# A change to a kernel

A Trainium2 kernel in raw Bass. Each change is traced through the code before it is run; then its result is given, and at the end why.

## The inputs

From the reference program:

~~~python
D_MODEL = 1024
BATCH = 1
SEQ = 512
DEPTH = 2
CTX_LEN = 256
GRID_W = 64
DEEPNORM_ALPHA = (2.0 * DEPTH) ** 0.25
DEEPNORM_BETA = (8.0 * DEPTH) ** -0.25
LN_EPS = 1e-6
SSD_HEAD_DIM = 64
D_SSD = D_MODEL
SSD_HEADS = D_SSD // SSD_HEAD_DIM
SSD_GROUPS = 4
SSD_HPG = SSD_HEADS // SSD_GROUPS
SSD_STATE = 128
SSD_CHUNK = 128
CONV_W = 5
CONV_CH = D_SSD + 2 * SSD_GROUPS * SSD_STATE
POOL_GROUPS = 4
POOL_CH = D_MODEL // 8
POOL_WINDOWS = (2, 4, 8, 16)
POOL_OUT = D_MODEL // POOL_GROUPS
PEER_HEADS = 8
N_KEYS = 128
N_EXPERTS = N_KEYS * N_KEYS
PEER_TOPK = 16
PEER_QDIM = 256
D_HALF = PEER_QDIM // 2
PEER_BLOCK = 128
COL_B = D_SSD
COL_C = COL_B + SSD_GROUPS * SSD_STATE
COL_DTF = COL_C + SSD_GROUPS * SSD_STATE
COL_DTB = COL_DTF + SSD_HEADS
SCAN_COLS = COL_DTB + SSD_HEADS
COL_Z = SCAN_COLS
COL_POOL = COL_Z + D_SSD
COL_GP = COL_POOL + POOL_GROUPS * POOL_CH
COL_GS = COL_GP + D_MODEL
W_IN_COLS = COL_GS + D_MODEL
~~~

The reference program's inputs, by name, type and shape:

~~~text
x: float32 [1, 512, 1024]
c: float32 [1, 1024]
ctx: float32 [1, 256, 1024]
c_ctx: float32 [1024]
w_mod: float32 [2, 1024, 6144]
b_mod: float32 [2, 6144]
w_in: float32 [2, 1024, 5664]
conv_w: float32 [2, 5, 2048]
conv_b: float32 [2, 2048]
a_log: float32 [2, 2, 16]
dt_bias: float32 [2, 2, 16]
d_skip: float32 [2, 16]
ssd_norm_g: float32 [2, 1024]
w_ssd_out: float32 [2, 1024, 1024]
pool_w: float32 [2, 4, 128, 256]
pool_scale: float32 [2, 1024]
w_o: float32 [2, 1024, 1024]
ln_g: float32 [2, 2, 1024]
ln_b: float32 [2, 2, 1024]
w_q: float32 [2, 1024, 2048]
sub_keys: float32 [2, 8, 2, 128, 128]
u_tab: float32 [2, 16384, 1024]
v_tab: float32 [2, 16384, 1024]
~~~

## The kernel

This version passes the check below. Parts that the changes do not touch are left out, as marked.

~~~python
from contextlib import ExitStack
import numpy as np
import concourse.bass as bass
from concourse import mybir
F32 = mybir.dt.float32
U32 = mybir.dt.uint32
F32R = mybir.dt.float32r
ALU = mybir.AluOpType
ACT = mybir.ActivationFunctionType
AX_X = mybir.AxisListType.X
LATENT, CONTEXT = 0, 1
P = 128
D = 1024
KT = D // P
DEPTH = 2
SEQ, CTX_LEN, GRID_W = 512, 256, 64
ALPHA = (2.0 * DEPTH) ** 0.25
EPS = 1e-6
HEADS, HEAD_DIM, GROUPS = 16, 64, 4
HPG = HEADS // GROUPS
GW = HPG * HEAD_DIM
CONV_W = 5
SCAN_TILES = 16
X_TILES, B_TILES = 8, 4
POOL_WINDOWS = (2, 4, 8, 16)
PEER_HEADS, N_KEYS, TOPK = 8, 128, 16
# ... lines 27 to 30 left out
WIDE = 256
PC_CONV, PC_BIAS, PC_SCALE, PC_NORM, PC_N = 0, 80, 96, 104, 112
# ... lines 33 to 36 left out
WIDE_SLOTS = 3
# ... lines 38 to 42 left out
RING = 8
NJ = 2
QUAD = P // NJ
RANKS = 16 // NJ
PAD = 8
NEG = -3.0e38
A_HT, A_XTOK, A_BT, A_CT, A_BTOK, A_ZS, A_HIN, A_SCR, A_ROWS = 0, 4096, 8192, 10240, 12288, 14336, 18432, 24576, 32000
A_TMP = A_HIN + 4096
# ... lines 51 to 55 left out
HALF = SEQ // 2
class Bag:
    pass
class Signal:
    def __init__(self, k, name):
        self.sem = k.ctx.enter_context(k.nc.semaphore(name))
        self.base = 0
    def at(self, n):
        return self.base + n
    def advance(self, n):
        self.base += n
def setup(nc, ctx, io):
    k = Bag()
    k.nc, k.ctx, k.io, k.wide_plan, k.wide_next = nc, ctx, io, [], 0
    k.used_up = 0
    k.free, k.place, k.sig, k.pre = SBUF_FREE, {}, {}, {}
# ... lines 72 to 82 left out
    k.gates = alias("pooled_gates", [P, 8, SEQ], "wide_high", dt=F32)
    k.rows = alias("norm_rows", [P, 2, D], "wide_high", NJ * D, dt=F32)
    k.ident = sb("identity", [P, P])
# ... lines 86 to 92 left out
    k.hfin = sb("final_states", [P, 2, D])
    k.arena = sb("arena", [P, ARENA])
# ... lines 95 to 101 left out
    k.ps = ctx.enter_context(nc.psum_tensor("banks", [P, 8, BANK], F32))
# ... lines 103 to 106 left out
    k.mod_used = Signal(k, "mod_used")
# ... lines 108 to 111 left out
    k.mod_parts = Signal(k, "mod_parts")
# ... lines 113 to 128 left out
    k.turn_copied = Signal(k, "turn_copied")
# ... lines 130 to 134 left out
    k.dt_vec = Signal(k, "dt_vec")
    k.dt_act = Signal(k, "dt_act")
    k.cum_ready = Signal(k, "cum_ready")
    k.xs_ready = Signal(k, "xs_ready")
    k.state_ready = Signal(k, "state_ready")
    k.state_added = Signal(k, "state_added")
# ... lines 141 to 157 left out
    k.mixed_ready = Signal(k, "mixed_ready")
    k.gp_proj = Signal(k, "gp_proj")
    k.gp_sig = Signal(k, "gp_sig")
    k.yp_proj = Signal(k, "yp_proj")
# ... lines 162 to 175 left out
    for name in ("top_ready", "soft_done", "picked", "matched", "chosen", "spread", "idx_ready", "gate_copied",
                 "masks_ready", "dots", "lhs_ready", "slot_free", "acc_ready", "acc_read", "copy_proj", "copy_ready"):
        k.sig[name] = Signal(k, name)
    (k.top_ready, k.soft_done, k.picked, k.matched, k.chosen, k.spread, k.idx_ready, k.gate_copied, k.masks_ready,
     k.dots, k.lhs_ready, k.slot_free, k.acc_ready, k.acc_read, k.copy_proj, k.copy_ready) = k.sig.values()
    k.stored = Signal(k, "stored")
    k.decay_ready = Signal(k, "decay_ready")
    k.cum_turned = Signal(k, "cum_turned")
    k.cum_moved = Signal(k, "cum_moved")
    k.cum_kept = Signal(k, "cum_kept")
    k.sums_landed = [Signal(k, f"sums_landed{i}") for i in range(4)]
    k.dt_parts = Signal(k, "dt_parts")
    k.dt_moved = Signal(k, "dt_moved")
    for name in ("turn", "h", "proj", "evac", "pad", "conv", "out"):
        k.pre[name] = Signal(k, "pre_" + name)
# ... lines 191 to 196 stand in the diff
    k.half_h = Signal(k, "half_h")
    k.half_proj = Signal(k, "half_proj")
    k.half_out = Signal(k, "half_out")
    k.half_kept = [Signal(k, f"half_kept{i}") for i in range(2)]
    k.pooled = Signal(k, "pooled")
    k.part_ready = Signal(k, "part_ready")
    k.part_kept = [Signal(k, f"part_kept{i}") for i in range(2)]
    k.wide_landed = [Signal(k, f"wide_landed{i}") for i in range(WIDE_SLOTS)]
# ... lines 205 to 207 left out
    out, at = [], 0
# ... lines 209 to 213 left out
def bc(ap, shape):
    return ap.unsqueeze(2).to_broadcast(shape)
def load_wides(k, sp, upto):
    upto = min(upto, len(k.wide_plan))
    while k.wide_next < upto:
        n = k.wide_next
        layer, block = k.wide_plan[n]
        if n >= WIDE_SLOTS:
            sp.wait_ge(k.wide_used.sem, n - WIDE_SLOTS + 1)
        sp.dma_start(k.wide[:, n % WIDE_SLOTS].rearrange("p t c -> p (t c)"),
                     k.io["wide"][layer, block]).then_inc(k.wide_landed[n % WIDE_SLOTS].sem, 16)
        k.wide_next += 1
def round_wides(k, act, last):
    while k.next_round <= last:
        n = k.next_round
        act.wait_ge(k.wide_landed[n % WIDE_SLOTS].sem, 16 * (n // WIDE_SLOTS + 1))
# ... lines 230 to 235 left out
def cut_wides(k, engine, last, unit=None):
# ... lines 237 to 253 left out
def finish_used(k, pe):
    if k.used_up:
        pe.drain().then_inc(k.wide_used.sem, k.used_up)
        k.used_up = 0
def keep_busy(k, bank, count):
    for _ in range(count):
        k.nc.tensor.matmul(k.ps[:, bank, 0:P], k.ident[:], k.ident[:], start=True, stop=True)
# ... lines 261 to 271 left out
        last = nc.tensor.matmul(out, ll, rh, start=False, stop=(kt == KT - 1))
# ... lines 273 to 281 left out
def modulate(k, act, v, T, at=0):
# ... lines 283 to 293 left out
def modulate_rest(k, dve, v, low, T, at=0):
# ... lines 295 to 306 left out
def stage_mods(k):
    nc, io = k.nc, k.io
# ... lines 309 to 312 left out
    mods = more_mods(k, 0, 0, brow, parts, 0, 1, n_blk)
    with nc.Block() as block:
        @block.sync
        def _(sp):
# ... lines 317 to 331 left out
        def _(act):
# ... lines 333 to 338 left out
        def _(pool):
# ... lines 340 to 343 left out
        def _(pe):
# ... lines 345 to 355 left out
def more_mods(k, layer, first, rows, parts, w0, rounds, per, alone=False):
    nc, io = k.nc, k.io
    ready0, used0, bias0, kept0 = k.mod_ready.base, k.mod_used.base, k.mod_bias.base, k.mod_kept.base
    parts0, moved0 = k.mod_parts.base, k.mod_moved.base
    parts = parts.rearrange("p (a c) -> p a c", a=2)
    span, count = per * WIDE, rounds * per
    bank = (lambda i: 7) if alone else (lambda i: 6 + i % 2)
    def load(sp, r):
        cut = slice(first * WIDE + r * span, first * WIDE + (r + 1) * span)
        if r:
            sp.wait_ge(k.mod_kept.sem, kept0 + 16 * r)
        sp.dma_start(rows[0:1, 0:span], io["b_mod"][0:1, layer, cut]).then_inc(k.mod_bias.sem, 16)
    def keep(sp, r):
        cut = slice(first * WIDE + r * span, first * WIDE + (r + 1) * span)
        sp.wait_ge(k.mod_used.sem, used0 + (r + 1) * per)
        sp.dma_start(io["mods"][layer, :, cut], rows[0:2, 0:span]).then_inc(k.mod_kept.sem, 16)
    def multiply(pe, i):
        if i < count:
            n = w0 + i
            pe.wait_ge(k.wide_landed[n % WIDE_SLOTS].sem, 16 * (n // WIDE_SLOTS + 1))
            if i >= 2 and not alone:
                pe.wait_ge(k.mod_used.sem, used0 + i - 1)
            for kt in range(KT):
                q = kt % 4
                last = nc.tensor.matmul(k.ps[32 * q:32 * q + 32, bank(i), 0:WIDE], k.csil[:, kt],
                                        k.wide[:, n % WIDE_SLOTS, kt], start=(kt < 4), stop=(kt >= 4))
                signal_used(k, last)
            last.then_inc(k.mod_parts.sem, 1)
            k.used_up += 1
        if i >= 1 and not alone:
            combine(pe, i - 1)
# ... lines 387 to 396 left out
    def take(act, i):
        move(act, i)
        if i >= 1:
            copy_out(act, i - 1)
# ... lines 401 to 413 left out
    m.load, m.keep, m.multiply, m.take, m.done, m.count = load, keep, multiply, take, done, count
# ... lines 415 to 423 left out
    (_, xtok, BT, CT, Btok, zs, hin, scr, pcols, hrow, wdt, modc, dts) = carve(
        k, 8 * 512, 4 * D, 4 * 512, 4 * 512, 4 * 512, 4 * D, 6 * D, A_ROWS - A_SCR, PC_N, HR_N, KT * 32, 16, 4 * 288)
    r = lambda ap, n: ap.rearrange("p (a b) -> p a b", a=n)
    v.xtok, v.BT, v.CT, v.Btok, v.zs = (r(xtok, 4), r(BT, 4), r(CT, 4), r(Btok, 4), r(zs, 4))
    v.hraw = r(k.arena[:, A_TMP:A_TMP + 2 * SEQ], 2)
    v.hin = hin.rearrange("p (d c e) -> p d c e", d=2, c=3)
    v.pcols, v.hrow, v.wdt, v.modc = pcols, hrow, r(wdt, KT), r(modc, 2)
    v.scr = scr
    v.raw_hin = hin
    v.dt, v.dta, v.e32, v.eac, v.dte, v.tmp32 = (r(dts[:, i * 128:(i + 1) * 128], 4) for i in range(6))
    v.cum = r(dts[:, 768:768 + 256], 4)
    v.ctot = r(dts[:, 1024:1024 + 128], 4)
# ... lines 436 to 439 left out
def stage_project(k, layer, stream, w0, full, kept=0):
    nc, io = k.nc, k.io
    T = SEQ if stream == 0 else CTX_LEN
    NT, tb = T // P, (2 if stream == 0 else 0)
# ... lines 444 to 448 left out
    mods = io["mods"][layer, stream]
# ... lines 450 to 456 left out
    decay = decay_steps(k, v, NT, 4)
# ... lines 458 to 463 left out
    with nc.Block() as block:
        @block.sync
        def _(sp):
            sp.dma_start(v.modc, mods[0:2 * D].rearrange("(a t p) -> p a t", a=2, p=P),
                         allow_slow_non_contiguous=True).then_inc(k.cols_loaded.sem, 16)
            sp.dma_start(v.pcols, io["pcols"][layer]).then_inc(k.loaded.sem, 16)
# ... lines 470 to 484 left out
        def _(pe):
            turn_tokens(k, pe, NT, tb)
            def turn(m):
                src = sx_or_bt(m)
# ... lines 489 to 535 left out
        def _(act):
# ... lines 537 to 584 left out
        def _(dve):
# ... lines 586 to 635 left out
def decay_steps(k, v, NT, bank):
# ... lines 637 to 651 left out
    def steps(dve):
        dve.wait_ge(k.dt_act.sem, act0 + 1)
        nc.vector.scalar_tensor_tensor(dt, dt, 0.0, v.tmp32[:, nt], ALU.max, ALU.add)
        dve.drain()
        ea = v.hrow[:, HR_ALOG:HR_ALOG + 32].unsqueeze(1).to_broadcast([P, NT, 32])
        nc.vector.scalar_tensor_tensor(v.dta[:, nt], dt, -1.0, ea, ALU.mult, ALU.mult).then_inc(k.dt_vec.sem, 1)
    def sums(pe):
        pe.wait_ge(k.dt_vec.sem, vec0 + 2)
        for t in range(NT):
            for d in range(2):
                nc.tensor.matmul(k.ps[:, bank, t * 64 + d * 16:t * 64 + d * 16 + 16], k.tri[:, d],
                                 v.dta[:, t, d * 16:d * 16 + 16], start=True, stop=True)
            last = nc.tensor.matmul(k.ps[:, bank, t * 64 + 32:t * 64 + 64], k.ones[:], v.dta[:, t],
                                    start=True, stop=True)
        last.then_inc(k.cum_ready.sem, 1)
    def rests(dve):
        dve.wait_ge(k.cum_ready.sem, cum0 + 1)
        nc.vector.tensor_copy(v.cum[:, nt], k.ps[:, bank, 0:NT * 64].rearrange("p (t c) -> p t c", c=64))
        dve.drain()
        nc.vector.tensor_tensor(v.e32[:, nt], v.cum[:, nt, 32:64], v.cum[:, nt, 0:32], ALU.subtract) \
            .then_inc(k.dt_vec.sem, 1)
# ... lines 673 to 677 left out
    def weights(dve):
        dve.wait_ge(k.dt_act.sem, act0 + 2)
        nc.vector.tensor_tensor(v.dte[:, nt], v.tmp32[:, nt], dt, ALU.mult)
    s = Bag()
    s.biased, s.logs, s.steps, s.sums, s.rests, s.decays, s.weights = biased, logs, steps, sums, rests, decays, weights
# ... lines 683 to 686 left out
def stage_states(k, layer, stream, w0=None, rows=True, mod_layer=0, first=0, count=0):
    nc, io = k.nc, k.io
    T = SEQ if stream == 0 else CTX_LEN
    NT = T // P
    v = mixer_views(k)
    xs = v.scr[:, 0:2 * D].rearrange("p (a b) -> p a b", a=2)
    hsum = v.scr[:, 2 * D:3 * D]
    ctx = stream == 1
    cum_rows = v.scr[0:32, 3 * D + 512:3 * D + 512 + T].rearrange("p (t c) -> p t c", t=NT)
    kept0 = k.cum_kept.base
    steps = [(d, t, o) for d in range(2)
             for o, t in enumerate(range(NT) if d == 0 else reversed(range(NT)))
             if ctx or o < NT - 1]
    mods = more_mods(k, mod_layer, first, k.gates[:].rearrange("p a c -> p (a c)"), v.scr[:, 3 * D:3 * D + 512], w0, 1, count) if count else None
    each = 3 if ctx else 1
    row0 = [x.base for x in k.sums_landed]
    with nc.Block() as block:
        @block.sync
        def _(sp):
            if mods:
                mods.load(sp, 0)
            if rows:
                sp.wait_ge(k.cum_moved.sem, k.cum_moved.at(1))
                sp.dma_start(io["cum"].rearrange("t r c -> r t c")[:, 0:NT], cum_rows).then_inc(k.cum_kept.sem, 16)
            if mods:
                load_wides(k, sp, w0 + 2 + WIDE_SLOTS)
            if rows:
                sp.wait_ge(k.cum_kept.sem, kept0 + 16)
# ... lines 715 to 720 left out
        def _(dve):
            heads = lambda ap: ap.rearrange("p (h e) -> p h e", h=HEADS)
            def scale_x(n):
                d, t, _ = steps[n]
                if n >= 2:
                    dve.wait_ge(k.state_ready.sem, k.state_ready.at(n - 1))
                nc.vector.tensor_tensor(heads(xs[:, n % 2]), heads(v.xtok[:, t]),
                                        bc(v.dte[:, t, d * 16:d * 16 + 16], [P, HEADS, HEAD_DIM]), ALU.mult) \
                    .then_inc(k.xs_ready.sem, 1)
            scale_x(0)
            for n, (d, t, o) in enumerate(steps):
# ... lines 732 to 735 left out
                src = (k.hfin[:, d] if not ctx else None) if o == 0 else v.hin[:, d, o - 1]
# ... lines 737 to 740 left out
                dve.wait_ge(k.state_ready.sem, k.state_ready.at(n + 1))
                st = k.ps[:, 2 + 2 * (n % 2):4 + 2 * (n % 2)].rearrange("p a b -> p (a b)")
# ... lines 743 to 746 left out
                last.then_inc(k.state_added.sem, 1)
                dve.drain()
        @block.scalar
        def _(act):
            if rows:
                act.wait_ge(k.cum_turned.sem, k.cum_turned.at(1))
                nc.scalar.copy(cum_rows, k.ps[0:32, 0, 0:T].rearrange("p (t c) -> p t c", t=NT)).then_inc(k.cum_moved.sem, 1)
# ... lines 754 to 762 left out
        def _(pe):
            if rows:
                for t in range(NT):
                    last = nc.tensor.transpose(k.ps[0:32, 0, t * P:(t + 1) * P], v.cum[:, t, 0:32], k.ident[:])
                last.then_inc(k.cum_turned.sem, 1)
            for i in range(2 if mods else 0):
                mods.multiply(pe, i)
            for n, (d, t, o) in enumerate(steps):
                pe.wait_ge(k.xs_ready.sem, k.xs_ready.at(n + 1))
                if n >= 2:
                    pe.wait_ge(k.state_added.sem, k.state_added.at(n - 1))
# ... lines 774 to 777 left out
                last.then_inc(k.state_ready.sem, 1)
                for i in range(2 + each * n, 2 + each * (n + 1) if n < len(steps) - 1 else mods.count + 1) if mods else ():
                    mods.multiply(pe, i)
            if rows and mods:
                pe.wait_ge(k.mod_used.sem, k.mod_used.at(-1))
# ... lines 783 to 797 left out
def load_sums(k, sp, v, n, t, d, g):
    h0 = d * 16 + g * HPG
    sp.dma_start(sum_rows(v)[:, n % 4].rearrange("p h c -> p (h c)"),
                 k.io["cum"][t, h0:h0 + HPG].rearrange("h c -> (h c)").unsqueeze(0).to_broadcast([P, HPG * P])) \
        .then_inc(k.sums_landed[n % 4].sem, 16)
def unit_decays(k, act, v, n, t, d, g, row0):
    act.wait_ge(k.sums_landed[n % 4].sem, row0[n % 4] + 16 * (n // 4 + 1))
    tile = decay_tiles(v)[n % 4]
    for h in range(HPG):
        col = d * 16 + g * HPG + h
        last = k.nc.scalar.activation(tile[:, h], sum_rows(v)[:, n % 4, h], ACT.Relu, bias=v.cum[:, t, col:col + 1],
                                      scale=-1.0)
    last.then_inc(k.seg_ready.sem, 1)
    act.drain()
    k.nc.scalar.activation(tile, tile, ACT.Exp, scale=-1.0).then_inc(k.decay_ready.sem, 1)
def products_bc(k, v, t, bank):
    for gg in range(GROUPS):
# ... lines 815 to 821 stand in the diff
    ctx = stream == 1
    v = mixer_views(k)
    s = v.scr
    cbm = s[:, 0:1024].rearrange("p (d c) -> p d c", d=2)
    cum_rows, m_buf = sum_rows(v), decay_tiles(v)
    xd = k.arena[:, A_HT:A_HT + 4 * D].rearrange("p (a d c) -> p a d c", a=2, d=2)
    ysum = s[:, 1024:1024 + D]
    ytmp = s[:, 2048:2048 + D]
    sq = s[:, 7168:7168 + 256]
    ss = v.e32[:, :, 0:GROUPS]
    heads = lambda ap: ap.rearrange("p (h e) -> p h e", h=HEADS)
    units = [(t, d, g) for t in range(NT) for d in range(2) for g in range(GROUPS)]
# ... lines 834 to 837 left out
    row0 = [x.base for x in k.sums_landed]
    gates = k.gates[:].rearrange("p a c -> p (a c)")
    mods = more_mods(k, mod_layer, first, gates[:, 4096 - count * WIDE:4096], k.arena[:, A_BTOK:A_BTOK + 512],
                     w0, 1, count, alone=True)
    turns = {4 * i: i for i in range(count)}
    turns[len(units) - 1] = count
    with nc.Block() as block:
        @block.gpsimd
        def _(pool):
            def scale_x(t):
                if t >= 2:
                    pool.wait_ge(k.y_ready.sem, k.y_ready.at(t - 1))
                for dd in range(2):
                    pool.tensor_tensor(heads(xd[:, t % 2, dd]), heads(v.xtok[:, t]),
                                       bc(v.dt[:, t, dd * 16:dd * 16 + 16], [P, HEADS, HEAD_DIM]), ALU.mult) \
                        .then_inc(k.xd_ready.sem, 1)
# ... lines 854 to 856 left out
        def _(sp):
# ... lines 858 to 868 left out
        def _(pe):
            def intra(n):
# ... lines 871 to 881 left out
                last.then_inc(k.y_ready.sem if g == GROUPS - 1 and d == 1 else k.group_summed.sem, 1)
# ... lines 883 to 912 left out
        def _(act):
# ... lines 914 to 939 left out
        def _(dve):
# ... lines 941 to 945 left out
            def mask(t, d):
                if d == 0:
                    dve.wait_ge(k.cb_ready.sem, k.cb_ready.at(t + 1))
                last = nc.vector.tensor_tensor(cbm[:, d].rearrange("p (g c) -> p g c", g=GROUPS),
                                               k.ps[:, CB].rearrange("p (g c) -> p g c", g=GROUPS),
                                               k.tri[:, d].unsqueeze(1).to_broadcast([P, GROUPS, P]), ALU.mult)
# ... lines 952 to 954 left out
            def add_inter(t, d):
                if (t, d) in inters:
                    i = inters.index((t, d))
                    dve.wait_ge(k.inter_ready.sem, k.inter_ready.at(i + 1))
                    dve.drain()
                    nc.vector.tensor_tensor(heads(ytmp), heads(k.ps[:, INT:INT + 2].rearrange("p a b -> p (a b)")),
                                            bc(v.eac[:, t, d * 16:d * 16 + 16], [P, HEADS, HEAD_DIM]), ALU.mult) \
                        .then_inc(k.inter_read.sem, 1)
# ... lines 963 to 968 stand in the diff
            for n, (t, d, g) in enumerate(units):
                if (d, g) == (0, 1) and t >= 1:
                    add_y(t - 1)
                dve.wait_ge(k.decay_ready.sem, k.decay_ready.at(n + 1))
                nc.vector.tensor_tensor(m_buf[n % 4], m_buf[n % 4],
                                        cbm[:, d, g * P:(g + 1) * P].unsqueeze(1).to_broadcast([P, HPG, P]),
                                        ALU.mult).then_inc(k.m_ready.sem, 1)
# ... lines 976 to 1032 left out
def stage_merge(k, layer, stream, w0, kept=0):
    nc, io = k.nc, k.io
    T = SEQ if stream == 0 else CTX_LEN
    NT, tb = T // P, (2 if stream == 0 else 0)
    grid = stream == 0
    ROWS, COLS = (SEQ // GRID_W, GRID_W) if grid else (1, CTX_LEN)
# ... lines 1039 to 1041 left out
    pool_w = s[:, 0:1024].rearrange("p (g c) -> p g c", g=4)
    icnt = s[:, 1024:1024 + 2048].rearrange("p (g c) -> p g c", g=4)[:, :, 0:T]
    sig = s[:, 3072:3072 + 1024].rearrange("p (a b) -> p a b", a=2)
# ... lines 1045 to 1050 left out
    SW = COLS + 2 * PAD
    pa = k.arena[:, 8192:8192 + ROWS * SW].rearrange("p (r c) -> p r c", r=ROWS)
    pb = k.arena[:, 8192 + 640:8192 + 640 + ROWS * SW].rearrange("p (r c) -> p r c", r=ROWS)
    pc = k.arena[:, 8192 + 1280:8192 + 1280 + ROWS * SW].rearrange("p (r c) -> p r c", r=ROWS)
    ra = k.arena[:, 10240:10240 + 1536].rearrange("p (r c) -> p r c", r=24)
    rb = k.arena[:, 12288:12288 + 1536].rearrange("p (r c) -> p r c", r=24)
    rc = s[:, 5120:5120 + 1536].rearrange("p (r c) -> p r c", r=24)
    tmp = k.arena[:, 12288 + 1536:12288 + 2048]
    sgs = k.arena[:, A_HIN:A_HIN + 4096].rearrange("p (m c) -> p m c", m=8)
    merged = k.arena[:, A_BT:A_BT + 4096].rearrange("p (m c) -> p m c", m=8)
    mixed = k.arena[:, A_TMP:A_TMP + 2048].rearrange("p (g c) -> p g c", g=4)
# ... lines 1062 to 1070 left out
    mods = io["mods"][layer, stream]
    with nc.Block() as block:
        @block.sync
        def _(sp):
            if kept:
                for g in range(4):
                    sp.dma_start(mixed[:, g, 0:kept], io["pre_pool"][g, :, 0:kept]).then_inc(k.reloaded[0].sem, 16)
            sp.dma_start(pool_w, io["pool_w"][layer]).then_inc(k.loaded.sem, 16)
            ic = (io["icnt_grid"] if grid else io["icnt_line"])
            sp.dma_start(icnt, ic.unsqueeze(0).to_broadcast([P, 4, T])).then_inc(k.loaded.sem, 16)
# ... lines 1081 to 1083 left out
            if kept:
                for m in range(8):
                    sp.dma_start(sgs[:, m, 0:kept], io["pre_gs"][m, :, 0:kept]).then_inc(k.reloaded[1].sem, 16)
                for m in range(8):
                    sp.dma_start(gp_kept[:, m], io["pre_gp"][m, :, 0:kept]).then_inc(k.reloaded[2].sem, 16)
            load_wides(k, sp, w0 + 10 + WIDE_SLOTS)
            sp.wait_ge(k.merged0.sem, k.merged0.at(8))
            for dst, src in ((lng, io["ln_g"][layer, 0]), (lnb, io["ln_b"][layer, 0])):
                sp.dma_start(dst, src.unsqueeze(0).to_broadcast([P, D])).then_inc(k.loaded.sem, 16)
# ... lines 1093 to 1095 left out
        def _(pe):
# ... lines 1097 to 1161 left out
        def _(act):
# ... lines 1163 to 1182 left out
            for m in range(8):
# ... lines 1184 to 1189 left out
                if kept and m == 3:
                    act.wait_ge(k.reloaded[1].sem, S0 + 128)
# ... lines 1192 to 1194 left out
            for m in range(8):
# ... lines 1196 to 1200 left out
                if kept:
                    if m == 0:
                        act.wait_ge(k.reloaded[2].sem, G0 + 128)
# ... lines 1204 to 1206 left out
            for kt in range(KT):
                act.wait_ge(k.yt_turned.sem, k.yt_turned.at(kt + 1))
                nc.scalar.activation(k.act_a[:, kt, 0:T], k.ps[:, YT[kt % 4], 0:T], ACT.Copy,
                                     scale=v.pcols[:, PC_NORM + kt:PC_NORM + kt + 1]).then_inc(k.y_hi.sem, 1)
            for m in range(8):
# ... lines 1212 to 1214 left out
                nc.scalar.copy(k.act_c[:, m, 0:T], merged[:, m, 0:T]).then_inc(k.merged_hi.sem, 1)
# ... lines 1216 to 1219 left out
        def _(pool):
            cut_wides(k, pool, w0 + n_wide - 1)
        @block.vector
        def _(dve):
# ... lines 1224 to 1230 left out
            if kept:
                dve.wait_ge(k.reloaded[0].sem, P0 + 64)
# ... lines 1233 to 1237 left out
            for m in range(8):
                dve.wait_ge(k.yp_proj.sem, k.yp_proj.at(m + 1))
# ... lines 1240 to 1247 left out
                if 1 <= m <= NT:
                    y = v.zs[:, m - 1].rearrange("p (g c) -> p g c", g=GROUPS)
                    nc.vector.tensor_tensor(y, y, bc(rinv[:, m - 1], [P, GROUPS, GW]), ALU.mult).then_inc(k.yn_ready.sem, 1)
# ... lines 1251 to 1272 left out
            for n, (q, t) in enumerate(output_order(NT)):
# ... lines 1274 to 1276 left out
                nc.vector.tensor_tensor(tmp[:, 0:WIDE], k.ps[:, n % 4, 0:WIDE], g1row[:, quarter], ALU.mult).then_inc(k.mix_read.sem, 1)
# ... lines 1278 to 1291 left out
    for x in (k.gp_proj, k.gp_sig, k.yp_proj, k.merged0, k.gs_proj, k.gs_sig, k.ys_proj, k.merged1,
# ... lines 1293 to 1297 left out
    for x in (k.var_ready, k.std_ready):
        x.advance(n_now)
    return w0 + n_wide
def reload_views(k):
    v, e = mixer_views(k), Bag()
    e.mixed = v.scr[:, 2048:4096].rearrange("p (g c) -> p g c", g=4)
    e.icnt = v.scr[:, 4096:6144].rearrange("p (g c) -> p g c", g=4)
# ... lines 1305 to 1360 stand in the diff
                if m == X_TILES:
                    pe.wait_ge(k.reloaded[1].sem, B + 16 * B_TILES)
                src = tiles[:, m] if m < X_TILES else v.BT[:, m - X_TILES]
                if m >= 4:
                    pe.wait_ge(k.turn_copied.sem, k.turn_copied.at(m - 3))
# ... lines 1366 to 1377 stand in the diff
            for m in range(X_TILES + B_TILES):
                act.wait_ge(k.turned.sem, k.turned.at(m + 1))
# ... lines 1380 to 1413 stand in the diff
    for x in (k.turned, k.turn_copied):
        x.advance(X_TILES + B_TILES)
# ... lines 1416 to 1421 stand in the diff
    padded = across[0]
    dve.drain()
    nc.vector.tensor_copy(padded[:, :, PAD:PAD + COLS], rows(plane))
    dve.drain()
    def widen(bufs, count, axis_cut):
        src, w, step = bufs[0], 2, 0
        while True:
            extra = (win - w) // 2
            lo, n = PAD - extra, count + 2 * extra
            left, right = (1, 0) if w == 2 else (w // 4, w // 4)
            dst = bufs[1 + step % 2]
            nc.vector.tensor_tensor(axis_cut(dst, lo, lo + n), axis_cut(src, lo - left, lo - left + n),
                                    axis_cut(src, lo + right, lo + right + n), ALU.add)
            dve.drain()
            if w == win:
                return dst
            src, w, step = dst, 2 * w, step + 1
    box = widen(across, COLS, lambda ap, a, b: ap[:, :, a:b])[:, :, PAD:PAD + COLS]
    if down:
        nc.vector.tensor_copy(down[0][:, PAD:PAD + ROWS], box)
        dve.drain()
        box = widen(down, ROWS, lambda ap, a, b: ap[:, a:b])[:, PAD:PAD + ROWS]
    nc.vector.tensor_tensor(rows(tmp), box, rows(icnt), ALU.mult)
    dve.drain()
    nc.vector.tensor_tensor(plane, tmp, plane, ALU.subtract).then_inc(k.mixed_ready.sem, 1)
def stage_finish(k, layer, w0):
    nc, io = k.nc, k.io
    T, NT, tb = SEQ, SEQ // P, 2
# ... lines 1450 to 1458 left out
    tmp = s[:, 0:512]
# ... lines 1460 to 1465 left out
    mods = io["mods"][layer, LATENT]
    P0, G0 = k.reloaded[0].base, k.reloaded[1].base
    with nc.Block() as block:
        @block.sync
        def _(sp):
            for m in range(8):
                sp.dma_start(merged[:, m], io["pre_part"][m]).then_inc(k.reloaded[0].sem, 16)
            for m in range(8):
                sp.dma_start(sgs[:, m], io["pre_gs"][m]).then_inc(k.reloaded[1].sem, 16)
            for dst, src in ((g1row, mods[2 * D:3 * D]), (lng, io["ln_g"][layer, 0]), (lnb, io["ln_b"][layer, 0])):
                sp.dma_start(dst, src.unsqueeze(0).to_broadcast([P, D])).then_inc(k.loaded.sem, 16)
# ... lines 1477 to 1481 left out
        def _(pe):
# ... lines 1483 to 1515 left out
        def _(act):
            nc.scalar.activation(rms[:, 0:NT], v.e32[:, 0:NT, 0:GROUPS], ACT.Sqrt, bias=k.eps[:],
                                 scale=1.0 / GW).then_inc(k.rms_ready.sem, 1)
            round_wides(k, act, w0)
            for kt in range(KT):
                act.wait_ge(k.yt_turned.sem, k.yt_turned.at(kt + 1))
                nc.scalar.activation(k.act_a[:, kt, 0:T], k.ps[:, YT[kt % 4], 0:T], ACT.Copy,
                                     scale=v.pcols[:, PC_NORM + kt:PC_NORM + kt + 1]).then_inc(k.y_hi.sem, 1)
            round_wides(k, act, w0 + 1)
            for m in range(8):
# ... lines 1526 to 1528 left out
                nc.scalar.copy(k.act_c[:, m, 0:T], merged[:, m, 0:T]).then_inc(k.merged_hi.sem, 1)
# ... lines 1530 to 1533 left out
        def _(pool):
# ... lines 1535 to 1537 left out
        def _(dve):
# ... lines 1539 to 1541 left out
            for t in range(NT):
                y = v.zs[:, t].rearrange("p (g c) -> p g c", g=GROUPS)
                nc.vector.tensor_tensor(y, y, bc(rinv[:, t], [P, GROUPS, GW]), ALU.mult).then_inc(k.yn_ready.sem, 1)
# ... lines 1545 to 1592 left out
def peer_views(k, NT):
    v = Bag()
    ring, h2T, scores, lhs, small, spare, pre = carve(k, RING * 2 * D, NT * D, NT * 2048, 8 * QUAD, 2536, D,
# ... lines 1596 to 1610 left out
        v.pcols = pre[:, 7200:7200 + 96]
# ... lines 1612 to 1618 left out
        v.pcols = pre[:, 592:688]
# ... lines 1620 to 1627 left out
    b.Btok, b.xs, b.xtok = rows(2048, 1024), rows(3072, 512), rows(4096, 2048)
    b.e32, b.tmp32, b.dta, b.dte, b.ctot = (rows(3584 + 64 * i, 64) for i in range(5))
    b.cum, b.eac = rows(3584 + 320, 128), b.dta
    b.dt, b.hrow = v.stage.rearrange("p a (t c) -> p (a t) c", t=2), v.pcols[:, 0:HR_N]
    return b
def chooser(k, layer, v):
    nc = k.nc
    at = [0]
# ... lines 1636 to 1640 left out
    spare, cand = small(256), small(256)
# ... lines 1642 to 1737 left out
def weave(*threads):
    heads = [[next(g, None), n, g] for n, g in enumerate(threads)]
    while True:
# ... lines 1741 to 1743 left out
        first = min(live, key=lambda h: (h[0], h[1]))
        first[0] = next(first[2], None)
def stage_peer(k, layer, stream, w0, last_stage, ahead=False):
    nc, io = k.nc, k.io
    T = SEQ if stream == 0 else CTX_LEN
    NT, tb = T // P, (2 if stream == 0 else 0)
# ... lines 1750 to 1754 left out
    mods = io["mods"][layer, stream]
# ... lines 1756 to 1764 left out
    AN = AT // P
# ... lines 1766 to 1783 left out
    kept0 = [x.base for x in k.pre_kept]
# ... lines 1785 to 1794 left out
    if back:
        b = back_views(v)
        decay = decay_steps(k, b, AN, 6)
# ... lines 1798 to 1804 left out
    with nc.Block() as block:
        @block.sync
        def _(sp):
# ... lines 1808 to 1811 left out
                sp.dma_start(v.pcols, io["pcols"][ahead_layer, :, 0:96]).then_inc(k.cols_loaded.sem, 16)
# ... lines 1813 to 1820 left out
            if ahead:
                for e in range(ITEMS):
# ... lines 1823 to 1825 left out
                    if e == 0:
                        dst, src = io["pre_dt"][:, 0:AN * 32], v.stage[:, 0, 0:AN * 32]
# ... lines 1828 to 2176 left out
        def _(pe):
# ... lines 2178 to 2297 left out
            def halves():
# ... lines 2299 to 2308 left out
                for e in range(HALF_ITEMS):
# ... lines 2310 to 2318 left out
                    for kt in range(KT):
                        if kt and kt % 2 == 0:
                            yield half_at(e) + kt
                        out, part = k.ps[:, 6, 0:HALF], slice(e % 2 * P, (e % 2 + 1) * P)
# ... lines 2323 to 2331 left out
            def states():
# ... lines 2333 to 2346 left out
                for r, (d, g) in enumerate(rounds):
                    yield round_at(r) + 3.0
                    pe.wait_ge(k.xs_ready.sem, k.xs_ready.at(r + 1))
                    if r == 0:
                        pe.wait_ge(k.turn_copied.sem, k.turn_copied.at(BACK_M))
                    if r >= 2:
                        pe.wait_ge(k.state_added.sem, k.state_added.at(r - 1))
# ... lines 2354 to 2356 left out
                    last.then_inc(k.state_ready.sem, 1)
# ... lines 2358 to 2377 left out
            def retrieve():
# ... lines 2379 to 2381 left out
                for u in range(UNITS):
                    t = u // PEER_HEADS
                    a = 2 * (t % 2)
                    first, final = u % PEER_HEADS == 0, u % PEER_HEADS == PEER_HEADS - 1
# ... lines 2386 to 2421 left out
        for name, count in (("turn", KT), ("h", KT), ("proj", ITEMS), ("evac", ITEMS), ("pad", 1), ("conv", PRE_SCAN),
                            ("out", ITEMS)):
# ... lines 2424 to 2452 left out
def build(nc, io):
    with ExitStack() as ctx:
        k = setup(nc, ctx, io)
        plan = k.wide_plan
        blocks = lambda layer, *spans: [(layer, b) for a, z in spans for b in range(a, z)]
        queries = (W_Q, W_MOD)
        mixer = ((W_SCAN, W_POOL), (W_POOL, W_GP), (W_GS, W_SSD), (W_GP, W_GS), (W_SSD, W_Q))
        early, late = (W_MOD, W_MOD + 8), (W_MOD + 8, N_WIDE)
        plan += blocks(0, early, *mixer[:1], late, *mixer[1:], queries, (W_SCAN, W_SSD))
        plan += blocks(1, early, (W_MOD + 8, W_MOD + 16)) + blocks(0, (W_SSD, W_Q), queries)
        plan += blocks(1, (W_SCAN, W_SCAN + PRE_BLOCKS[4]), (W_Z, W_POOL), *mixer[1:4], *mixer[:1], (W_MOD + 16, N_WIDE), *mixer[1:], queries)
        w = stage_mods(k)
        w = stage_project(k, 0, CONTEXT, w, True)
        w = stage_states(k, 0, CONTEXT, w, mod_layer=0, first=8, count=12)
# ... lines 2467 to 2475 stand in the diff
        stage_states(k, 1, LATENT)
        w = stage_outputs(k, LATENT, False, w, 1, 16, 8)
        w = stage_merge(k, 1, LATENT, w, HALF)
        stage_peer(k, 1, LATENT, w, True)
def wide_blocks(w):
    n = w.shape[1] // WIDE
    return w.reshape(KT, P, n, WIDE).transpose(2, 1, 0, 3).reshape(n, P, KT * WIDE)
def inverse_counts(length, win):
    t = np.arange(length)
    lo, hi = np.maximum(t - win // 2, 0), np.minimum(t + win - 1 - win // 2, length - 1)
    return (1.0 / (hi - lo + 1)).astype(np.float32)
def kernel(x, c, ctx, c_ctx, w_mod, b_mod, w_in, conv_w, conv_b, a_log, dt_bias, d_skip,
# ... lines 2488 to 2525 left out
    io = {}
    for name, a in arrays.items():
        arrays[name] = np.ascontiguousarray(a)
        io[name] = nc.dram_tensor(f"in_{name}", a.shape, F32, kind="ExternalInput").ap()
    io["mods"] = nc.dram_tensor("mod_rows", (DEPTH, 2, 6 * D), F32, kind="Internal").ap()
    for name, tiles in (("pre_scan", SCAN_TILES), ("pre_z", 8), ("pre_pool", 4), ("pre_gp", 8), ("pre_gs", 8), ("pre_part", 8)):
        io[name] = nc.dram_tensor(name, (tiles, P, SEQ), F32, kind="Internal").ap()
    io["cum"] = nc.dram_tensor("cum_rows", (4, 32, P), F32, kind="Internal").ap()
    io["pre_dt"] = nc.dram_tensor("pre_dt", (P, P), F32, kind="Internal").ap()
# ... lines 2535 to 2538 left out
~~~

## The check

Each version is built for the chip and then run in the instruction-level simulator with its race detector on. The run must end, and the outputs must be finite and agree with the reference within bounds. A version can fail by a data race, a semaphore race, a deadlock, NaN or inf, wrong values, a read of memory that it has not written, or a refusal by the build. The simulator fills memory that was never written with NaN and refuses most reads of bytes that still belong to an earlier tile.

## Change 1, to the kernel above

~~~diff
--- before.py
+++ after.py
@@ -191,6 +191,7 @@
     k.pre_kept = [Signal(k, f"pre_kept{i}") for i in range(4)]
     k.reloaded = [Signal(k, f"reloaded{i}") for i in range(4)]
     k.early_in = Signal(k, "early_in")
+    k.z_back = Signal(k, "z_back")
     k.back_in = Signal(k, "back_in")
     k.back_landed = [Signal(k, f"back_landed{i}") for i in range(2)]
     k.half_turned = Signal(k, "half_turned")
@@ -815,7 +816,7 @@
         last = k.nc.tensor.matmul(k.ps[:, bank, gg * P:(gg + 1) * P], v.BT[:, gg, t * P:(t + 1) * P],
                                   v.CT[:, gg, t * P:(t + 1) * P], start=True, stop=True)
     last.then_inc(k.cb_ready.sem, 1)
-def stage_outputs(k, stream, squares_here, w0, mod_layer, first, count):
+def stage_outputs(k, stream, squares_here, w0, mod_layer, first, count, z_landed=0):
     nc, io = k.nc, k.io
     T = SEQ if stream == 0 else CTX_LEN
     NT = T // P
@@ -963,6 +964,8 @@
                     dve.drain()
                     nc.vector.tensor_tensor(ysum, ysum, ytmp, ALU.add)
             def gate(t):
+                if z_landed and t == 0:
+                    dve.wait_ge(k.z_back.sem, z_landed)
                 dve.drain()
                 nc.vector.tensor_tensor(v.zs[:, t], v.zs[:, t], ysum, ALU.mult).then_inc(k.gated.sem, 1)
             mask(0, 0)
@@ -1305,56 +1308,108 @@
     e.pool_w = v.scr[:, 6144:7168].rearrange("p (g c) -> p g c", g=4)
     e.hrow, e.dt, e.pcols = v.hrow, v.dt, v.pcols
     return e
-def stage_reload(k, layer):
+def stage_reload_states(k, layer, w0, mod_layer, first, count):
     nc, io = k.nc, k.io
     NT, ROWS, COLS = SEQ // P, SEQ // GRID_W, GRID_W
     v = mixer_views(k)
     tiles = k.arena[:, A_HT:A_HT + 4096].rearrange("p (m c) -> p m c", m=X_TILES)
+    xs = k.arena[:, A_HT:A_HT + 2 * D].rearrange("p (a b) -> p a b", a=2)
+    hsum = k.arena[:, A_HT + 2 * D:A_HT + 3 * D]
+    mod_parts = k.arena[:, A_HT + 3 * D:A_HT + 3 * D + 512]
+    cum_rows = k.arena[0:32, A_HT + 3 * D + 512:A_HT + 4 * D].rearrange("p (t c) -> p t c", t=NT)
     early = reload_views(k)
     mixed, icnt, pool_w = early.mixed, early.icnt, early.pool_w
     SW = COLS + 2 * PAD
-    pa = v.raw_hin[:, 0:ROWS * SW].rearrange("p (r c) -> p r c", r=ROWS)
-    pb = v.raw_hin[:, 640:640 + ROWS * SW].rearrange("p (r c) -> p r c", r=ROWS)
-    ra = v.raw_hin[:, 1280:1280 + 1536].rearrange("p (r c) -> p r c", r=24)
-    rb = v.raw_hin[:, 2816:2816 + 1536].rearrange("p (r c) -> p r c", r=24)
+    spare = k.gates[:].rearrange("p a c -> p (a c)")
+    sig = spare[:, 0:1024].rearrange("p (a c) -> p a c", a=2)
+    mod_rows = spare[:, 1024:2048]
+    pa, pb, pc = (spare[:, at:at + ROWS * SW].rearrange("p (r c) -> p r c", r=ROWS) for at in (2048, 2688, 3328))
+    zs = k.arena[:, A_ZS:A_ZS + 4096]
+    ra, rb = (zs[:, at:at + 1536].rearrange("p (r c) -> p r c", r=24) for at in (0, 1536))
+    part = zs[:, 3072:4096].rearrange("p (a c) -> p a c", a=2)
     tmp = v.scr[:, 0:512]
-    pc = v.raw_hin[:, 4352:4352 + ROWS * SW].rearrange("p (r c) -> p r c", r=ROWS)
     rc = v.scr[:, 512:512 + 1536].rearrange("p (r c) -> p r c", r=24)
-    part = v.raw_hin[:, 5120:6144].rearrange("p (a c) -> p a c", a=2)
-    sig = k.gates
-    decay = decay_steps(k, v, NT, 6)
-    X, B, C, Z = (k.reloaded[i].base for i in range(4))
+    decay = decay_steps(k, v, NT, 4)
+    X, B, C, G = (x.base for x in k.reloaded)
+    kept0, rests_done = k.cum_kept.base, k.dt_vec.base
+    row0 = [x.base for x in k.sums_landed]
+    steps = [(d, t, o) for d in range(2) for o, t in enumerate(range(NT) if d == 0 else reversed(range(NT)))
+             if o < NT - 1]
+    heads = lambda ap: ap.rearrange("p (h e) -> p h e", h=HEADS)
+    mods = more_mods(k, mod_layer, first, mod_rows, mod_parts, w0, 2, count // 2)
     with nc.Block() as block:
         @block.sync
         def _(sp):
+            def gate_rows(m):
+                sp.dma_start(sig[:, m % 2], io["pre_gp"][m]).then_inc(k.reloaded[3].sem, 16)
+            def store(m):
+                sp.wait_ge(k.part_ready.sem, k.part_ready.at(m + 1))
+                sp.dma_start(io["pre_part"][m], part[:, m % 2]).then_inc(k.part_kept[m % 2].sem, 16)
+            def wides(i):
+                load_wides(k, sp, w0 + i + WIDE_SLOTS)
+            def z_rows(pair):
+                for b in range(4):
+                    sp.dma_start(v.zs[:, 2 * pair:2 * pair + 2, b * WIDE:(b + 1) * WIDE],
+                                 io["pre_z"][2 * b + pair].rearrange("p (t c) -> p t c", t=2)).then_inc(k.z_back.sem, 16)
             for m in range(X_TILES):
                 sp.dma_start(tiles[:, m], io["pre_scan"][m]).then_inc(k.reloaded[0].sem, 16)
             for m in range(B_TILES):
                 sp.dma_start(v.BT[:, m], io["pre_scan"][X_TILES + m]).then_inc(k.reloaded[1].sem, 16)
-            for m in range(8):
-                sp.dma_start(sig[:, m], io["pre_gp"][m]).then_inc(k.reloaded[3].sem, 16)
+            gate_rows(0)
+            gate_rows(1)
             for m in range(B_TILES):
                 sp.dma_start(v.CT[:, m], io["pre_scan"][X_TILES + B_TILES + m]).then_inc(k.reloaded[2].sem, 16)
-            for b in range(4):
-                for pair in range(2):
-                    sp.dma_start(v.zs[:, 2 * pair:2 * pair + 2, b * WIDE:(b + 1) * WIDE],
-                                 io["pre_z"][2 * b + pair].rearrange("p (t c) -> p t c", t=2)).then_inc(k.reloaded[2].sem, 16)
-            def store(m):
-                sp.wait_ge(k.part_ready.sem, k.part_ready.at(m + 1))
-                sp.dma_start(io["pre_part"][m], part[:, m % 2]).then_inc(k.part_kept[m % 2].sem, 16)
-            for m in range(8):
-                store(m)
-            sp.wait_ge(k.reloaded[2].sem, C + 16 * (B_TILES + 8))
+            mods.load(sp, 0)
+            wides(1)
+            sp.wait_ge(k.cum_moved.sem, k.cum_moved.at(1))
+            sp.dma_start(io["cum"].rearrange("t r c -> r t c")[:, 0:NT], cum_rows).then_inc(k.cum_kept.sem, 16)
+            store(0)
+            store(1)
+            gate_rows(2)
+            gate_rows(3)
+            wides(2)
+            store(2)
+            store(3)
+            gate_rows(4)
+            gate_rows(5)
+            sp.wait_ge(k.cum_kept.sem, kept0 + 16)
+            sp.wait_ge(k.mixed_ready.sem, k.mixed_ready.at(4))
+            for n in range(4):
+                load_sums(k, sp, v, n, 0, 0, n)
+            wides(3)
+            store(4)
+            store(5)
+            gate_rows(6)
+            gate_rows(7)
+            z_rows(0)
+            wides(4)
+            store(6)
+            store(7)
+            mods.keep(sp, 0)
+            mods.load(sp, 1)
             for i in range(2):
                 sp.wait_ge(k.part_kept[i].sem, k.part_kept[i].at(64))
+            z_rows(1)
+            wides(count)
+            mods.keep(sp, 1)
         @block.tensor
         def _(pe):
             def mix(m):
                 pe.wait_ge(k.mixed_ready.sem, k.mixed_ready.at(m // 2 + 1))
                 if m >= 2:
                     pe.wait_ge(k.part_ready.sem, k.part_ready.at(m - 1))
-                nc.tensor.matmul(k.ps[:, 4 + m % 2], pool_w[:, m // 2, (m % 2) * P:(m % 2 + 1) * P],
+                nc.tensor.matmul(k.ps[:, m % 2], pool_w[:, m // 2, (m % 2) * P:(m % 2 + 1) * P],
                                  mixed[:, m // 2], start=True, stop=True).then_inc(k.yp_proj.sem, 1)
+            def state(n):
+                d, t, _ = steps[n]
+                pe.wait_ge(k.xs_ready.sem, k.xs_ready.at(n + 1))
+                if n >= 2:
+                    pe.wait_ge(k.state_added.sem, k.state_added.at(n - 1))
+                for g in range(GROUPS):
+                    last = nc.tensor.matmul(k.ps[:, 2 + 2 * (n % 2) + g // 2, (g % 2) * GW:(g % 2 + 1) * GW],
+                                            v.Btok[:, t, g * P:(g + 1) * P], xs[:, n % 2, g * GW:(g + 1) * GW],
+                                            start=True, stop=True)
+                last.then_inc(k.state_ready.sem, 1)
             for m in range(X_TILES + B_TILES):
                 if m == 0:
                     pe.wait_ge(k.reloaded[0].sem, X + 16 * X_TILES)
@@ -1366,12 +1421,40 @@
                 for t in range(NT):
                     last = nc.tensor.transpose(k.ps[:, m % 4, t * P:(t + 1) * P], src[:, t * P:(t + 1) * P], k.ident[:])
                 last.then_inc(k.turned.sem, 1)
-            for g in range(4):
-                if g == 0:
-                    decay.sums(pe)
-                mix(2 * g)
-                mix(2 * g + 1)
-            keep_busy(k, 7, 8)
+            decay.sums(pe)
+            mods.multiply(pe, 0)
+            pe.wait_ge(k.turn_copied.sem, k.turn_copied.at(X_TILES + B_TILES))
+            mix(0)
+            mix(1)
+            pe.wait_ge(k.dt_vec.sem, rests_done)
+            for t in range(NT):
+                last = nc.tensor.transpose(k.ps[0:32, 5, t * P:(t + 1) * P], v.cum[:, t, 0:32], k.ident[:])
+            last.then_inc(k.cum_turned.sem, 1)
+            mix(2)
+            mix(3)
+            mods.multiply(pe, 1)
+            state(0)
+            mix(4)
+            mix(5)
+            mods.multiply(pe, 2)
+            pe.wait_ge(k.cum_moved.sem, k.cum_moved.at(1))
+            state(1)
+            mix(6)
+            mix(7)
+            mods.multiply(pe, 3)
+            state(2)
+            mods.multiply(pe, 4)
+            state(3)
+            mods.multiply(pe, 5)
+            state(4)
+            mods.multiply(pe, 6)
+            state(5)
+            mods.multiply(pe, 7)
+            mods.multiply(pe, 8)
+            pe.wait_ge(k.mod_used.sem, k.mod_used.at(-1))
+            pe.wait_ge(k.reloaded[2].sem, C + 16 * B_TILES)
+            products_bc(k, v, 0, 6)
+            finish_used(k, pe)
         @block.scalar
         def _(act):
             decay.logs(act)
@@ -1380,34 +1463,73 @@
                 dst = (v.xtok[:, :, m * P:(m + 1) * P] if m < X_TILES
                        else v.Btok[:, :, (m - X_TILES) * P:(m - X_TILES + 1) * P])
                 nc.scalar.copy(dst, k.ps[:, m % 4].rearrange("p (t c) -> p t c", c=P)).then_inc(k.turn_copied.sem, 1)
+            mods.take(act, 0)
             decay.decays(act)
+            act.wait_ge(k.cum_turned.sem, k.cum_turned.at(1))
+            nc.scalar.copy(cum_rows, k.ps[0:32, 5, 0:SEQ].rearrange("p (t c) -> p t c", t=NT)).then_inc(k.cum_moved.sem, 1)
+            for i in range(1, count + 1):
+                mods.take(act, i)
+                if i == 4:
+                    act.wait_ge(k.yp_proj.sem, k.yp_proj.at(8))
+                    unit_decays(k, act, v, 0, 0, 0, 0, row0)
+                if i == 5:
+                    unit_decays(k, act, v, 1, 0, 0, 1, row0)
         @block.vector
         def _(dve):
             nc.vector.memset(pa, 0.0)
             nc.vector.memset(ra, 0.0)
             def join(m):
-                if m == 0:
-                    dve.wait_ge(k.reloaded[3].sem, Z + 128)
+                dve.wait_ge(k.reloaded[3].sem, G + 32 * (m // 2 + 1))
                 dve.wait_ge(k.yp_proj.sem, k.yp_proj.at(m + 1))
                 if m >= 2:
                     dve.wait_ge(k.part_kept[m % 2].sem, k.part_kept[m % 2].at(16 * (m // 2)))
-                nc.vector.scalar_tensor_tensor(part[:, m % 2], k.ps[:, 4 + m % 2], v.pcols[:, PC_SCALE + m:PC_SCALE + m + 1],
-                                               sig[:, m], ALU.mult, ALU.mult).then_inc(k.part_ready.sem, 1)
+                nc.vector.scalar_tensor_tensor(part[:, m % 2], k.ps[:, m % 2], v.pcols[:, PC_SCALE + m:PC_SCALE + m + 1],
+                                               sig[:, m % 2], ALU.mult, ALU.mult).then_inc(k.part_ready.sem, 1)
+            def box(g):
+                box_means(k, dve, mixed[:, g], POOL_WINDOWS[g], ROWS, COLS, (pa, pb, pc), (ra, rb, rc), icnt[:, g], tmp)
+            def scale_x(n):
+                d, t, _ = steps[n]
+                if n >= 2:
+                    dve.wait_ge(k.state_ready.sem, k.state_ready.at(n - 1))
+                nc.vector.tensor_tensor(heads(xs[:, n % 2]), heads(v.xtok[:, t]),
+                                        bc(v.dte[:, t, d * 16:d * 16 + 16], [P, HEADS, HEAD_DIM]), ALU.mult) \
+                    .then_inc(k.xs_ready.sem, 1)
+            def state(n):
+                d, t, o = steps[n]
+                if n + 1 < len(steps):
+                    scale_x(n + 1)
+                src = k.hfin[:, d] if o == 0 else v.hin[:, d, o - 1]
+                nc.vector.tensor_tensor(heads(hsum), heads(src),
+                                        bc(v.ctot[:, t, d * 16:d * 16 + 16], [P, HEADS, HEAD_DIM]), ALU.mult)
+                dve.drain()
+                dve.wait_ge(k.state_ready.sem, k.state_ready.at(n + 1))
+                st = k.ps[:, 2 + 2 * (n % 2):4 + 2 * (n % 2)].rearrange("p a b -> p (a b)")
+                nc.vector.tensor_tensor(v.hin[:, d, o], hsum, st, ALU.add).then_inc(k.state_added.sem, 1)
+                dve.drain()
             decay.biased(dve)
-            for g, win in enumerate(POOL_WINDOWS):
-                if g == 2:
-                    decay.rests(dve)
-                if g == 3:
-                    decay.weights(dve)
-                box_means(k, dve, mixed[:, g], win, ROWS, COLS, (pa, pb, pc), (ra, rb, rc), icnt[:, g], tmp)
-                if g == 0:
-                    decay.steps(dve)
-                if g >= 1:
-                    join(2 * g - 2)
-                    join(2 * g - 1)
+            box(0)
+            decay.steps(dve)
+            box(1)
+            box(2)
+            decay.rests(dve)
+            join(0)
+            join(1)
+            box(3)
+            decay.weights(dve)
+            join(2)
+            join(3)
+            dve.wait_ge(k.turn_copied.sem, k.turn_copied.at(X_TILES))
+            dve.drain()
+            scale_x(0)
+            state(0)
+            join(4)
+            join(5)
+            state(1)
             join(6)
             join(7)
-    for x, n in zip(k.reloaded, (X_TILES, B_TILES, B_TILES + 8, 8)):
+            for n in range(2, len(steps)):
+                state(n)
+    for x, n in zip(k.reloaded, (X_TILES, B_TILES, B_TILES, 8)):
         x.advance(16 * n)
     for x in k.part_kept:
         x.advance(64)
@@ -1416,6 +1538,13 @@
     k.mixed_ready.advance(4)
     for x in (k.yp_proj, k.part_ready):
         x.advance(8)
+    for x in (k.xs_ready, k.state_ready, k.state_added):
+        x.advance(len(steps))
+    k.cum_turned.advance(1)
+    k.cum_moved.advance(1)
+    k.cum_kept.advance(16)
+    k.z_back.advance(128)
+    return w0 + count
 def box_means(k, dve, plane, win, ROWS, COLS, across, down, icnt, tmp):
     nc = k.nc
     rows = lambda ap: ap.rearrange("p (r c) -> p r c", r=ROWS)
@@ -2467,9 +2596,8 @@
         w = stage_outputs(k, CONTEXT, False, w, 0, 20, 4)
         w = stage_merge(k, 0, CONTEXT, w)
         w = stage_peer(k, 0, CONTEXT, w, False, ahead=True)
-        stage_reload(k, 0)
-        w = stage_states(k, 0, LATENT, w, mod_layer=1, first=0, count=8)
-        w = stage_outputs(k, LATENT, True, w, 1, 8, 8)
+        w = stage_reload_states(k, 0, w, 1, 0, 8)
+        w = stage_outputs(k, LATENT, True, w, 1, 8, 8, k.z_back.base)
         w = stage_finish(k, 0, w)
         w = stage_peer(k, 0, LATENT, w, False, ahead=True)
         w = stage_project(k, 1, LATENT, w, True, HALF)
~~~

### Trace

1. Hunks in order.
 - A semaphore `z_back` is added.
 - `stage_outputs` gains `z_landed`, and `gate(0)` waits on it.
 - `stage_reload` becomes `stage_reload_states`. It merges the reload, the pooled branch, the state recurrence and eight modulation blocks.
 - Buffers: `xs`, `hsum`, `mod_parts` and `cum_rows` lie over `tiles` (A_HT). `sig`, `mod_rows`, `pa`, `pb`, `pc` lie in `k.gates`. `ra`, `rb`, `part` lie in the zs area.
 - Banks: turns 0-3, mix 0-1, states 2-5, decay sums 4, cum turn 5, modulation 6-7, products 6.
 - Advances are added, and `build` makes one call in place of two.

2. `gate(0)` waits for `z_landed`. `z_rows` issues 4 DMAs per pair, two pairs, 16 each: 128. `k.z_back.advance(128)` runs before `build` evaluates `k.z_back.base`, so the wait is for 128, the full count. The Trainium skill's DMA page says that only the full increment means landed, and no wait uses an intermediate value. `reloaded[2]` falls to 64, and `x.advance` uses `B_TILES`, matching PE's `C + 16 * B_TILES`.

3. Spaces. `ROWS * SW` = 8*80 = 640, so `pa`, `pb`, `pc` fill 2048-3968 of 4096. `sig` is 0-1024 and `mod_rows` 1024-2048, where span = 4*256 = 1024. In zs, `ra` is 0-1536, `rb` 1536-3072, `part` 3072-4096. In A_HT, `xs` is 0-2048, `hsum` 2048-3072, `mod_parts` 3072-3584, `cum_rows` 3584-4096. Nothing overlaps inside a group.

4. Can a new writer of A_HT hit a tile that PE still reads? ACT writes `mod_parts` in `take(0)`, after `turned.at(12)`. It writes `cum_rows` later still. DVE writes `xs` and `hsum` after `turn_copied.at(X_TILES)`; that copy waited for turned 8, so PE has read all eight tiles. xtok is complete by the same wait, and PE waits for `turn_copied` 12 before reading Btok. The `dve.drain()` also settles `dte`.

5. Does `z_rows(0)` overwrite `ra` or `rb` in use? It covers columns 0-2048. SP has passed `mixed_ready.at(4)`, which the last subtract of `box(3)` increments after drains, and `store(5)`. `z_rows(1)` covers 2048-4096, including `part`. SP first waits for `part_kept` 64 on both halves, four stores each. Closed.

6. The `sig` ring: `gate_rows(2)` and `(3)` follow `store(1)`, which waits for part_ready 2, so `join(0)` and `join(1)` have read both halves. `join(m)` waits for G+32, 64, 96, 128 in pairs. The next pair is issued only after the joins of the previous pair, so no partial count is mixed. `part`: `join(2)` waits for `part_kept[0]` 16 from `store(0)`; `join(6)` waits for 48 from stores 0, 2, 4.

7. Banks. Mix into 0-1 comes after turn_copied 12, and mix(2) waits for part_ready 1. `state(0)` uses 2-3, after turn_copied 12. `state(1)` uses 4-5: bank 4 was read by `decay.rests`, and PE waited for `dt_vec` at `rests_done`; bank 5 was read by ACT, and PE waits for cum_moved 1. `state(2)` waits for state_added 1. Products write bank 6 after `mod_used.at(-1)`. With the base already advanced by `more_mods`, that is seven uses, so block 6, the last on bank 6, has been copied. The advance lies in left-out lines; `stage_states` uses the same expression.

8. `rests_done` is read after `decay_steps`. `sums` waits for vec0+2 and `rests` adds the third increment, so an advanced base gives vec0+3. The advance is left out. `rests` drains between writing `cum` and that increment.

9. Deadlock, first trips. SP stops in `wides(1)`: block w0+3 needs wide_used w0+1, given by `multiply(1)`. PE reaches it after mix(3), which needs part_ready 2. `join(1)` needs G+32, issued earlier, and yp_proj 2. ACT `take(0)` follows `multiply(0)`. Nothing there needs SP beyond `wides(1)`.

10. Middle. `wides(2)` needs `multiply(2)`, after `state(0)` and mix(5). mix(5) needs part_ready 4; `join(3)` needs G+64 and stores 0 and 1, all ahead of `wides(2)`. `multiply(2)` needs mod_used 1, from `take(1)`, whose bias was loaded before `wides(1)`. `wides(3)` needs `multiply(3)`, after mix(7) with part_ready 6; `join(5)` needs gate rows 4 and 5 and `store(3)`, both earlier. `join(6)` needs rows 6 and 7, after `wides(3)`, and `multiply(3)` does not need it. PE `state(3)` needs `scale_x(3)`, after `join(7)`; SP can issue those rows by then.

11. Last. `wides(4)` needs `multiply(4)`, before `state(3)`. `keep(0)` needs mod_used 4, from `take(4)`. `load(1)` follows it, so copying block 4 has its bias before `multiply(6)` waits for mod_used 5. `multiply(7)` needs block w0+7 from `wides(8)`, which waits for wide_used w0+5, already given by `multiply(5)`. Block w0+10 needs `finish_used`, which waits for seven uses, not for `keep(1)`. Closed.

12. ACT at i=4 waits for yp_proj 8, then for sums that SP issued before `wides(3)`. Both are reachable. The sums reload reads `cum` after cum_kept 16. Does `load_sums` write over `mixed` or `pool_w`, still read by mix(4) to mix(7)? The offsets of `sum_rows` and `decay_tiles` are left out. In `stage_outputs` the scratch not claimed by printed names is 3072-7168, and `m_buf` is indexed as a list could be, so sums at 4096-6144 (exactly `icnt`) would fit. Then `mixed_ready` 4 closes it for DVE, and yp_proj 8 guards the decay tiles. Not proved.

13. `state(0)` reads `v.ctot` in the block that makes it; `weights` waits for `dt_act` act0+2. Which activation in `decays` carries that increment is left out. If it is an early one, that wait alone does not order the ctot read.

14. The `keep(1)` DMA may be in flight at the end. It reads gates 1024-2048, and `stage_outputs` puts its rows at 2048-4096. A later total wait on mod_kept would need both increments. The printed lines show no overlap.

15. The recurrence: six steps, `src` is `hin[:, d, o - 1]` after a drain, and the closing drain protects `hsum`. `xs` reuse waits for `state_ready.at(n - 1)`. Advances of 6, 1, 1, 16 match the increments.

16. Weighing: no fault is met on the printed lines. The riskiest new access is the z reload over scratch, closed by the `part_kept` waits and `mixed_ready.at(4)`. The residue is the hidden order of ctot and the sums' placement. The forecast is a pass.

Verdict before the run: it passes the check (chance of passing: 77 in 100).

### Result

The version passed the check. It also gave the right result on a Trainium2 chip.

## Why change 1 passed

A near version failed with a data race:

~~~text
RaceCondition: Single-core race (core 0)
READ(arena_65) without proper synchronization with prior op WRITE(arena_65) which is DVE instruction #1381, but this READ is only synchronized with DVE instructions through #1379.
Prior Instruction I-10184 : DVE TensorTensor wait:S[dt_act]>=4 out=[dt.float32@arena_65_set+32976:[[33896, 128], [1, 128]]] in=[dt.float32@arena_65_set+33104:[[33896, 128], [1, 128]], dt.float32@arena_65_set+32464:[[33896, 128], [1, 128]]] op=AluOpType.mult 
[cut]
~~~

From that version to this one:

~~~diff
--- before.py
+++ after.py
@@ -1520,4 +1520,5 @@
             join(3)
             dve.wait_ge(k.turn_copied.sem, k.turn_copied.at(X_TILES))
+            dve.drain()
             scale_x(0)
             state(0)
~~~

The weak place is the hand-over of `v.dte` within DVE. `decay.weights(dve)` writes `v.dte[:, nt]`. After `join(2)` and `join(3)`, `scale_x(0)` reads it through `bc(v.dte[:, t, ...])`. The added `dve.drain()` stands before that read.

The near version differs only by lacking that line. Its message names a DVE TensorTensor with `wait:S[dt_act]>=4` and `op=AluOpType.mult`. Its output lies at 32976 and its inputs at 33104 and 32464, which are 128 above and 512 below. That is the layout of `dte`, `tmp32` and `dt`, so the write is `weights`. The reader is cut off and is likely `scale_x(0)`.

The wait `k.turn_copied.at(X_TILES)` is for ACT's copies, and neither it nor the waits in the joins prove anything about `weights`. DVE was synchronized through #1379, and the write is #1381.

The rule is in the message and in the Trainium skill's VectorE page: a same-engine read-after-write is not safe by program order. The PSUM page says that a drain waits for the engine to go idle. In the kernel before the change, `weights` and the read stood in different `nc.Block()` stages. The near version on a chip: not run. The skill measured one intervening DVE op as enough to remove the stale read, so harm there is unclear.

The trace in hindsight. The forecast was right. Step 4 decided it, in half a sentence: "The `dve.drain()` also settles `dte`". Step 16 then called the z reload the riskiest access, while the near run shows that the `dte` hand-over was the line that mattered.



Step 12 rested on a guess about where `sum_rows` and `decay_tiles` lie. Steps 8 and 13 rested on left-out lines of `decay_steps`, and step 7 on the left-out advance in `more_mods`. The passing run shows that neither doubt that step 16 kept, the order of `ctot` and the placement of the sums, is a race the detector reports. The chip run gave the right result.

To carry over. When stages in separate blocks are merged into one, check each value that one DVE instruction writes and a later DVE instruction reads: a drain, or a wait that proves the write, must stand between them, and a wait on another engine's semaphore may prove nothing.
